# A change to a kernel

A Trainium2 kernel in raw Bass. Each change is traced through the code before it is run; then its result is given, and at the end why.

## The inputs

From the reference program:

~~~python
D_MODEL = 1024
BATCH = 1
SEQ = 512
DEPTH = 1
N_HEADS = 8
HEAD_DIM = 64
ATTN_WIDTH = N_HEADS * HEAD_DIM
IDX_HEADS = 4
IDX_DIM = 64
TOPK_MAX = 256
Q_BLOCK = 128
POOL_WINDOWS = (2, 4, 8, 16)
POOL_GROUPS = 4
POOL_GROUP_DIM = 128
POOL_WIDTH = POOL_GROUPS * POOL_GROUP_DIM
D_FF = 2816
CONV_WIDTH = 3
EPS = 1e-6
N_MOD = 6
IN_SIZES = (ATTN_WIDTH, ATTN_WIDTH, ATTN_WIDTH,
            IDX_HEADS * IDX_DIM, IDX_DIM, IDX_HEADS,
            POOL_WIDTH,
            D_MODEL, D_MODEL)
IN_TOTAL = sum(IN_SIZES)
kernel_name = "hybrid_dsa_pool_convffn_block"
_drawn_inputs = setup_inputs
def setup_inputs(seed: int = 0) -> dict:
    key = jax.random.key(seed)
    ks = jax.random.split(key, 20)
    f = jnp.float32
    D = D_MODEL
    nrm = lambda k, shape, fan: jax.random.normal(k, shape, f) * (fan ** -0.5)
    return {
        "x": jax.random.normal(ks[0], (BATCH, SEQ, D), f),
        "c": jax.random.normal(ks[1], (BATCH, D), f),
        "w_ada": nrm(ks[2], (DEPTH, D, N_MOD * D), D) * 0.5,
        "b_ada": jax.random.normal(ks[3], (DEPTH, N_MOD * D), f) * 0.02,
        "norm1_g": 1.0 + 0.05 * jax.random.normal(ks[4], (DEPTH, D), f),
        "w_in": nrm(ks[5], (DEPTH, D, IN_TOTAL), D),
        "q_norm_g": 1.0 + 0.05 * jax.random.normal(ks[6], (DEPTH, HEAD_DIM), f),
        "k_norm_g": 1.0 + 0.05 * jax.random.normal(ks[7], (DEPTH, HEAD_DIM), f),
        "w_attn_br": nrm(ks[8], (DEPTH, ATTN_WIDTH, D), ATTN_WIDTH),
        "w_pool_grp": nrm(ks[9], (DEPTH, POOL_GROUPS, POOL_GROUP_DIM, POOL_GROUP_DIM), POOL_GROUP_DIM),
        "pool_scale": 1.0 + 0.1 * jax.random.normal(ks[10], (DEPTH, POOL_WIDTH), f),
        "w_pool_br": nrm(ks[11], (DEPTH, POOL_WIDTH, D), POOL_WIDTH),
        "w_out": nrm(ks[12], (DEPTH, D, D), D),
        "norm2_g": 1.0 + 0.05 * jax.random.normal(ks[13], (DEPTH, D), f),
        "w_up": nrm(ks[14], (DEPTH, D, 2 * D_FF), D),
        "conv_w": nrm(ks[15], (DEPTH, CONV_WIDTH, 2 * D_FF), CONV_WIDTH),
        "conv_b": jax.random.normal(ks[16], (DEPTH, 2 * D_FF), f) * 0.02,
        "w_down": nrm(ks[17], (DEPTH, D_FF, D), D_FF),
    }
def setup_inputs(seed=0):
    import zlib
    import numpy as np
    out = dict(_drawn_inputs(seed))
    spreads = {}
    factors = {'norm1_g': 3.005,
     'q_norm_g': 8.0,
     'k_norm_g': 8.0,
     'pool_scale': 3.569,
     'norm2_g': 3.736,
     'conv_b': 8.0}
    for name, (base, spread) in spreads.items():
        noise = np.random.default_rng([zlib.crc32(name.encode()), seed]).standard_normal(out[name].shape)
        drawn = base * np.exp(spread * noise) if base else spread * noise
        out[name] = __import__('jax').numpy.asarray(drawn.astype(out[name].dtype))
    for name, factor in factors.items():
        out[name] = (out[name] * factor).astype(out[name].dtype)
    return out
~~~

## The kernel

This version passes the check below. Parts that the changes do not touch are left out, as marked.

~~~python
from contextlib import ExitStack
import concourse.bass as bass
from concourse import mybir
F32 = mybir.dt.float32
F32R = mybir.dt.float32r
ALU = mybir.AluOpType
ACT = mybir.ActivationFunctionType
AX_X = mybir.AxisListType.X
P = 128
S, D, FF = 512, 1024, 2816
H, HD = 8, 64
IH = 4
TOPK = 128
TAPS = 3
EPS = 1e-6
NT = S // P
KD = D // P
KA = H * HD // P
KF = FF // P
NPAIR = H // 2
WINDOWS = (2, 4, 8, 16)
PAD = 16
WU = KD * P
C_Q, C_K, C_V, C_QI, C_KI = 0, 512, 1024, 1536, 1792
C_U = C_KI + HD + IH
C_GA, C_GP = C_U + 512, C_U + 512 + D
V_ADA, V_NORM1, V_NORM2, V_POOL, V_Q, V_K, V_END = 0, 48, 56, 64, 68, 69, 70
BIG = 1e32
FUTURE = -3.0e38
TAKEN = -3.4e38
TAKEN_BELOW = -3.2e38
NSTAGE = 3
NRING = 3
NBANK = 3
def slope(h):
    return 2.0 ** (-8.0 * (h + 1) / H)
def offset(i):
    return i * (i + 1) // 2 * P
NPAIRS = offset(NT)
STEPS = NT * H
SLOTS = STEPS + 4
ORDER = (0, 3, 1, 2)
FILLERS = tuple((kind, m + n) for kind, m in (("gp", 2), ("pb", 0), ("gp", 4), ("pb", 2), ("gp", 6), ("pb", 4),
                                              ("pb", 6), ("ga", 0), ("ga", 2)) for n in range(2))
MC, WC = 480, NT * 2 * H
ROW_LOADS = 11
# ... lines 47 to 53 stand in the diff
    "qi": ("in", C_QI, KD, "dve", 2), "kw": ("in", C_KI, KD, "dve", 1), "q": ("in", C_Q, KD, "dve", 2),
    "u": ("in", C_U, KD, "act", 2), "v": ("in", C_V, KD, "act", 2), "k": ("in", C_K, KD, "act", 2),
    "gp": ("in", C_GP, KD, "act", 2), "ga": ("in", C_GA, KD, "act", 2), "pb": ("pb", 0, KA, "dve", 4),
    "ab": ("ab", 0, KA, "dve", 4), "wo": ("out", 0, KD, "dve", 2),
}
class Schedule:
    def __init__(self):
        self.items = []
        self.last_use = []
        self.open = {}
        self.units = []
        self.item_of = []
        self.unit = {}
        self.chunk = {}
        self.bank = []
        self.before = []
        self.drains = []
        self.mods = KD
    def mod(self, j, q):
        self.items.append(("mod", j, q))
        self.mods += 2
        self.last_use.append(("mod", self.mods))
    def stage(self, w, columns, k0, k1, chunks):
        self.items.append(("w", w, columns, k0, k1, chunks))
        self.last_use.append(None)
        return len(self.items) - 1
    def split(self, item, part, name=None):
        self.units.append((self.items[item][4] - self.items[item][3], part))
        self.item_of.append(item)
        self.last_use[item] = ("unit", len(self.units))
        if name is not None:
            self.unit[name] = len(self.units) - 1
    def opens(self, name, drain):
        n = len(self.chunk)
        banks = NBANK - 1 if name in FILLERS else NBANK
        b = (self.bank[-1] + 1) % banks if n else 0
        self.before.append(max((k for k in range(n) if self.bank[k] == b), default=None))
        self.bank.append(b)
        self.chunk[name] = n
        self.drains.append(drain)
    def product(self, kind, m):
        if kind == "mg":
            self.units.append((1, m))
            self.item_of.append(None)
            self.unit[kind, m] = len(self.units) - 1
# ... lines 99 to 105 left out
def schedule():
# ... lines 107 to 113 left out
    for n, name in enumerate(FILLERS):
# ... lines 115 to 139 left out
def build_layer(nc, x, c, w_ada, b_ada, norm1_g, w_in, q_norm_g, k_norm_g, w_attn_br, w_pool_grp, pool_scale,
                w_pool_br, w_out, norm2_g, w_up, conv_w, conv_b, w_down, out):
    sch = schedule()
    drained_count = []
    so_far = {"act": 0, "dve": 0}
    for who in sch.drains:
        so_far[who] += 1
        drained_count.append((who, so_far[who]))
# ... lines 148 to 157 left out
    with ExitStack() as ctx:
        at = [nc.sbuf_base + (-nc.sbuf_base) % 32]
        def place(name, shape, dt, where=None):
# ... lines 161 to 163 left out
            if where is None:
# ... lines 165 to 180 left out
        stat = place("stat", [P, 3, NT * 2 * H], F32)
        tstat = place("tstat", [P, 4, NT], F32)
        alibi = place("alibi", [P, NT * H], F32)
        wi = place("wi", [P, NT * IH], F32)
        top8 = place("top8", [P, NT, 8], F32)
        smax = place("smax", [P, STEPS], F32)
        sbias = place("sbias", [P, STEPS], F32)
        ssum = place("ssum", [P, STEPS], F32)
        sinv = place("sinv", [P, STEPS], F32)
        hT_at = at[0]
        hT = place("hT", [P, 2, KD, S], F32R)
# ... lines 192 to 204 left out
        qT = arena("qT", [P, 2, KA, S], F32R, 0)
        kT = arena("kT", [P, 2, KA, S], F32R, 16)
        vS = arena("vS", [P, NT, 2, H, HD], F32R, 32)
# ... lines 208 to 211 left out
        qiT = arena("qiT", [P, 2, 2, S], F32R, 64)
        kiT = arena("kiT", [P, 2, S], F32R, 72)
# ... lines 214 to 244 left out
        banks = [ctx.enter_context(nc.psum_tensor(f"bank{n}", [P, S], F32)) for n in range(8)]
        SC, PT, OB = banks[3:5], banks[5:7], banks[7]
        HEADS = (OB, banks[2])
        def sem(name):
            return ctx.enter_context(nc.semaphore(name))
# ... lines 250 to 263 left out
        drained = {"act": sem("drained_act"), "dve": sem("drained_dve")}
# ... lines 265 to 294 left out
        kn_ok = sem("kn_ok")
        k_hi = sem("k_hi")
        k_lo = sem("k_lo")
        part_hi = sem("part_hi")
        wi_t = sem("wi_t")
        wi_row = sem("wi_row")
        wi_ok = sem("wi_ok")
        i_dot = sem("i_dot")
        i_relu = sem("i_relu")
        i_sum = sem("i_sum")
        sel_ok = sem("sel_ok")
        v_t = sem("v_t")
        v_hi = sem("v_hi")
        v_lo = sem("v_lo")
        w_step = sem("w_step")
        w_ok = sem("w_ok")
        pad_ok = sem("pad_ok")
        p_ok = sem("p_ok")
        p_hi = sem("p_hi")
        p_lo = sem("p_lo")
        linear = sem("linear")
        score = sem("score")
        logit_ok = sem("logit_ok")
        bias_ok = sem("bias_ok")
        exp_ok = sem("exp_ok")
        prob_ok = sem("prob_ok")
        prob_t = sem("prob_t")
# ... lines 322 to 329 stand in the diff
        x2_sq = sem("x2_sq")
        x2_add = sem("x2_add")
        x2_sum = sem("x2_sum")
        y_tap = sem("y_tap")
        silu_ok = sem("silu_ok")
        g_ok = sem("g_ok")
        gu_hi = sem("gu_hi")
        gu_lo = sem("gu_lo")
        out_t = sem("out_t")
        out_ok = sem("out_ok")
        class Progress:
            def __init__(self, eng, step):
                self.eng, self.step, self.n, self.last = eng, step, {}, None
            def did(self, ins, signal=None):
                signal = self.step if signal is None else signal
                self.n[id(signal)] = self.n.get(id(signal), 0) + 1
                ins.then_inc(signal, 1)
                self.last = (signal, self.n[id(signal)])
                return self.last
            def settle(self, mark=None):
                signal, n = mark or self.last
                self.eng.wait_ge(signal, n)
        def bank(name):
            return banks[sch.bank[sch.chunk[name]]]
        def await_chunk(eng, name):
            eng.wait_ge(used, sch.unit[name] + 1)
        def await_drained(eng, name):
            who, n = drained_count[sch.chunk[name]]
            eng.wait_ge(drained[who], n)
        def await_bank(eng, name):
            before = sch.before[sch.chunk[name]]
            if before is not None:
                who, n = drained_count[before]
                eng.wait_ge(drained[who], n)
# ... lines 364 to 370 left out
        def unit_source(n):
            nk, part = sch.units[n]
            item = sch.item_of[n]
            if item is None:
# ... lines 375 to 385 left out
        def _(sp):
            def load_item(n):
                item = sch.items[n]
                if n >= NSTAGE:
                    kind, count = sch.last_use[n - NSTAGE]
                    sp.wait_ge({"mod": mod_sum, "unit": low}[kind], count)
# ... lines 392 to 426 left out
            for r, src in ((V_Q, q_norm_g), (V_K, k_norm_g)):
                for half in range(2):
                    sp.dma_start(rows[r:r + 1, 0, half * HD:(half + 1) * HD], src).then_inc(rows_in, 16)
# ... lines 430 to 440 left out
            for n, item in enumerate(sch.items):
                if item[:3] == ("w", "up", (3 * P, FF + 3 * P)):
                    sp.wait_ge(used, sch.unit["wo", KD - 1] + 1)
# ... lines 444 to 452 left out
        def _(pool):
# ... lines 454 to 466 left out
            pool.affine_select(out=halves[:, 0:1], in_=halves[:, 0:1], compare_op=ALU.is_gt, fill=0.0, base=HD,
                               pattern=[[0, 1]], channel_multiplier=-1).then_inc(consts, 1)
            pool.affine_select(out=halves[:, 1:2], in_=halves[:, 1:2], compare_op=ALU.is_ge, fill=0.0, base=-HD,
# ... lines 470 to 483 left out
            def window_sums(g):
                pool.wait_ge(drained["act"], drained_count[sch.chunk["u", g]][1])
# ... lines 486 to 491 left out
                while have < WINDOWS[g]:
                    if have > 1:
                        pool.wait_ge(w_step, adds[0])
                    dst = wsum[0] if src is not wsum[0] else wsum[1]
# ... lines 496 to 508 left out
            def k_low(m):
                pool.wait_ge(k_hi, m + 1)
                pool.tensor_tensor(kT[:, 1, m, :], kraw[:, m, :], kT[:, 0, m, :].bitcast(F32),
                                   ALU.subtract).then_inc(k_lo, 1)
            def through(name):
                low_parts(sch.unit[name] + 1)
            def mod_rows(j, q):
                item = sch.items.index(("mod", j, q))
                await_item(pool, item)
                if q == 0:
                    pool.wait_ge(used, sch.unit["mg", KA - 2] + 1)
# ... lines 520 to 552 left out
            for n, name in enumerate(FILLERS):
# ... lines 554 to 556 left out
            for m in range(1, KD - 1):
                low_parts(min(sch.unit["wo", m] + 3, sch.unit["wo", KD - 1] + 1))
# ... lines 559 to 564 left out
        def _(act):
            me = Progress(act, act_step)
            made = [0]
            def high_parts(upto):
                while made[0] < min(upto, len(sch.units)):
                    n = made[0]
                    if sch.item_of[n] is None:
# ... lines 572 to 577 left out
                    me.did(act.activation(unit_split(n, 0), unit_source(n), ACT.Copy), high)
                    made[0] += 1
            def chunk(name):
                await_chunk(act, name)
                high_parts(sch.unit[name] + 1 + NRING)
            def store_copy(m):
# ... lines 584 to 586 left out
                me.did(act.activation(ost[:, m % 2, :, :], PT[m % 2][:, :].rearrange("p (t f) -> p t f", t=NT),
                                      ACT.Copy), out_ok)
# ... lines 589 to 596 left out
            for k in range(KD):
                if k % 2 == 0:
                    act.wait_ge(x_t, k + 1)
                    me.did(act.activation(xT[:, k, :], (SC + PT)[k % 4][:, :], ACT.Copy), x_kept[0])
            act.wait_ge(mean_ok, 1)
            me.did(act.activation(tstat[:, 2, :], tstat[:, 1, :], ACT.Sqrt), root_ok)
            for half in range(2):
                act.wait_ge(mod_first, 1)
                me.did(act.activation(mrow[:, half * S:(half + 1) * S], banks[half][0:1, :], ACT.Copy), mod_row)
            high_parts(NRING)
            def h_high(which, shift):
                act.wait_ge(mod_ok, shift + (2 if shift == 0 else 1))
                for k in range(KD):
                    act.wait_ge(n_ok, which * KD + k + 1)
                    me.did(act.activation(hT[:, 0, k, :], nrm[:, k % 2, :], ACT.Identity,
                                          bias=mod[:, shift * KD + k:shift * KD + k + 1]), h_hi)
            h_high(0, 0)
            for m in range(2):
                chunk(("qi", m))
                me.did(act.activation(qiT[:, 0, m, :], bank(("qi", m))[:, :], ACT.Copy), part_hi)
            chunk(("kw", 0))
            b = bank(("kw", 0))
            me.did(act.activation(wiT[0:IH, :], b[HD:HD + IH, :], ACT.Copy), wi_row)
            me.did(act.activation(kiT[0:HD, 0, :], b[0:HD, :], ACT.Copy), part_hi)
            me.did(act.activation(kiT[HD:P, 0, :], b[0:HD, :], ACT.Copy), part_hi)
            def index_relu(n):
                i = n // IH + 1
                act.wait_ge(i_dot, n + 1)
                if n >= 2:
                    act.wait_ge(i_sum, n - 1)
                me.did(act.activation(relu[:, n % 2, 0:(i + 1) * P], SC[n % 2][:, 0:(i + 1) * P], ACT.Relu,
                                      scale=HD ** -0.5), i_relu)
# ... lines 629 to 632 left out
            for m in range(KA):
                for k in index_steps(m)[:3]:
                    index_relu(k)
                chunk(("q", m))
                squared(m, ("q", m))
                me.did(act.activation(qT[:, 0, m, :], bank(("q", m))[:, :], ACT.Copy, scale=qgain[:, 0:1]), part_hi)
                for k in index_steps(m)[3:]:
                    index_relu(k)
            def v_high(m):
                act.wait_ge(v_t, m + 1)
                me.did(act.activation(vS[:, :, 0, 2 * m:2 * m + 2, :],
                                      PT[m % 2][:, :].rearrange("p (t h d) -> p t h d", t=NT, h=2), ACT.Copy), v_hi)
            def v_raw(m):
                chunk(("v", m))
                if m >= 2:
                    act.wait_ge(v_t, m - 1)
                me.did(act.activation(vraw[:, m % 2, :], bank(("v", m))[:, :], ACT.Copy), drained["act"])
            def mixed(g):
                name = ("mg", g)
                chunk(name)
                me.did(act.activation(mix[:, 0, g, :], bank(name)[:, :], ACT.Copy,
                                      scale=vec[:, V_POOL + g:V_POOL + g + 1]), part_hi)
            def k_spread(m):
                src = stat[:, 2, :].rearrange("p (t h) -> p t h", h=2 * H)[:, :, H + 2 * m:H + 2 * m + 2]
                if m == 0:
                    act.wait_ge(qk_inv, 1)
                me.did(act.activation(kroot[:, m, :].rearrange("p (t h d) -> p t h d", t=NT, h=2),
                                      src.unsqueeze(3).to_broadcast([P, NT, 2, HD]), ACT.Copy), kroot_ok)
            def k_high(m):
                act.wait_ge(kn_ok, m + 1)
                me.did(act.activation(kT[:, 0, m, :], kraw[:, m, :], ACT.Copy), k_hi)
            def u_raw(g):
                chunk(("u", g))
                if g >= 2:
                    act.wait_ge(p_ok, g - 1)
                me.did(act.activation(u[g % 2][:, PAD:PAD + S], bank(("u", g))[:, :], ACT.Copy), drained["act"])
            def pooled_high(g):
                act.wait_ge(p_ok, g + 1)
                if g >= 2:
                    act.wait_ge(used, sch.unit["mg", g - 2] + 1)
                me.did(act.activation(pooled[g % 2][:, 0, :], pmean[g % 2][:, :], ACT.Copy), p_hi)
            def k_raw(m):
                chunk(("k", m))
                squared(KA + m, ("k", m))
                me.did(act.activation(kraw[:, m, :], bank(("k", m))[:, :], ACT.Copy), drained["act"])
            def pool_gate(m):
                chunk(("gp", m))
                me.did(act.activation(ypool[:, m, :], bank(("gp", m))[:, :], ACT.Tanh, scale=0.5), drained["act"])
# ... lines 681 to 704 left out
            me.did(act.activation(stat[:, 1, :], stat[:, 0, :], ACT.Sqrt), qk_root)
            for m in range(KA):
                k_spread(m)
            pool_gate(0)
            k_high(0)
            mixed(KA - 1)
            k_high(1)
            def alibi_terms(t):
                h, i = step_of(t)
                n = (i + 1) * P
                if t == 0:
                    act.wait_ge(sel_ok, NT - 1)
                if t >= 2:
                    act.wait_ge(exp_ok, t - 1)
                me.did(act.activation(logit[:, t % 2, 0:n], dsel[:, offset(i):offset(i + 1)], ACT.Copy,
                                      scale=alibi[:, i * H + h:i * H + h + 1]), linear)
            alibi_terms(0)
            k_high(2)
            k_high(3)
            pool_gate(1)
            def gate(n):
                chunk(("ga", n))
                if n == 0:
                    act.wait_ge(used, sch.unit["pb", KD - 1] + 1)
                if n >= 4:
# ... lines 730 to 739 stand in the diff
                    h, i = step_of(t)
                    n = (i + 1) * P
                    act.wait_ge(bias_ok, t + 1)
                    if t >= 2:
                        act.wait_ge(prob_t, t - 1)
                    r = i * 2 * H + h
                    me.did(act.activation(prob[:, t % 2, 0:n], logit[:, t % 2, 0:n], ACT.Exp,
                                          bias=sbias[:, t:t + 1], scale=stat[:, 2, r:r + 1],
                                          accum_out=ssum[:, t:t + 1]), exp_ok)
                if 2 <= t < STEPS + 2:
                    n = (step_of(t - 2)[1] + 1) * P
                    act.wait_ge(prob_t, t - 1)
                    if t >= 4:
                        act.wait_ge(pv_ok, t - 3)
                    me.did(act.activation(pT[:, t % 2, 0, 0:n], PT[t % 2][:, 0:n], ACT.Copy), pt_hi)
                if t and filler(t - 1)[1] == "low":
                    kind, m = filler(t - 1)[0]
                    if kind == "gp":
                        pool_gate(m)
                    if kind == "ga":
                        gate(m)
                    if kind == "pb":
                        chunk((kind, m))
            gate(3)
            def load_mid(n):
                j, q = divmod(n, KD // 2)
                if n == 0:
                    act.wait_ge(exp_ok, STEPS)
                if n == 1:
                    act.wait_ge(used, sch.unit["pb", KD - 1] + 1)
# ... lines 770 to 773 left out
            def merged_high(m):
                act.wait_ge(m_ok, m + 1)
                me.did(act.activation(merged[:, 0, m, :], msum[:, m % 2, :], ACT.Copy, scale=0.5), m_hi)
            load_mid(0)
            load_mid(1)
            for m in range(0, KD, 2):
                for n in (m, m + 1):
                    chunk(("ab", n))
# ... lines 782 to 787 left out
            for m in range(KD):
                chunk(("wo", m))
# ... lines 790 to 802 left out
            def last_tap(kind, m, y):
                col = m if kind == "ua" else KF + m
                chunk((kind, m))
# ... lines 806 to 808 left out
            def gu_high(m):
                act.wait_ge(g_ok, m + 1)
                me.did(act.activation(guT[:, 0, m, :], ya[:, m % 2, :], ACT.Copy), gu_hi)
# ... lines 812 to 821 left out
            for m in range(0, KD, 2):
                for n in range(sch.unit["dn", m] - 4, sch.unit["dn", m] + 2):
                    act.wait_ge(used, n + 1)
                    high_parts(n + 1 + NRING)
                    if m and n == sch.unit["dn", m] - 2:
# ... lines 827 to 831 left out
        def _(dve):
# ... lines 833 to 835 left out
            def vectors():
# ... lines 837 to 841 left out
                me.did(dve.tensor_scalar(qgain[:, :], vec[:, V_Q:V_Q + 1], HD ** -0.5, None, ALU.mult), vecs)
                dve.wait_ge(consts, 11)
                me.did(dve.reciprocal(invn[:, :], invn[:, :]))
            def mod_row_of(j, k):
                q, r = divmod(k, 2)
# ... lines 847 to 899 left out
            def norm(which, shift):
                dve.wait_ge(root_b, which + 1)
                me.settle()
                def low_part(k):
                    dve.wait_ge(h_hi, which * KD + k + 1)
                    me.did(dve.scalar_tensor_tensor(
                        out=hT[:, 1, k, :], in0=nrm[:, k % 2, :], scalar=mod[:, shift * KD + k:shift * KD + k + 1],
                        in1=hT[:, 0, k, :].bitcast(F32), op0=ALU.add, op1=ALU.subtract), h_lo)
                for k in range(KD):
                    if k >= 2:
                        dve.wait_ge(h_lo, which * KD + k - 1)
                    me.did(dve.scalar_tensor_tensor(out=nrm[:, k % 2, :], in0=xT[:, k, :], scalar=gs[:, which, k:k + 1],
                                                    in1=SC[0][:, :], op0=ALU.mult, op1=ALU.mult), n_ok)
# ... lines 913 to 916 left out
            for k in range(1, KD, 2):
                dve.wait_ge(x_t, k + 1)
                me.did(copy_of(xT[:, k, :], (SC + PT)[k % 4][:, :]), x_kept[1])
# ... lines 920 to 930 left out
            def low_of(out_ap, full, hi, signal):
                me.did(dve.tensor_tensor(out_ap, full, hi.bitcast(F32), ALU.subtract), signal)
            for m in range(2):
                dve.wait_ge(part_hi, m + 1)
                low_of(qiT[:, 1, m, :], bank(("qi", m))[:, :], qiT[:, 0, m, :], drained["dve"])
            dve.wait_ge(part_hi, 4)
            b = bank(("kw", 0))
            me.did(dve.tensor_tensor(kiT[HD:P, 1, :], b[0:HD, :], kiT[0:HD, 0, :].bitcast(F32), ALU.subtract))
            low_of(kiT[0:HD, 1, :], b[0:HD, :], kiT[0:HD, 0, :], drained["dve"])
# ... lines 940 to 943 left out
            def index_sum(n):
                i, h = n // IH + 1, n % IH
                acc = row_of(iscore, i)
                dve.wait_ge(i_relu, n + 1)
# ... lines 948 to 969 left out
            for n in range(KA):
                for k in index_steps(n)[:3]:
                    index_sum(k)
                dve.wait_ge(part_hi, 4 + n + 1)
                me.did(dve.scalar_tensor_tensor(out=qT[:, 1, n, :], in0=bank(("q", n))[:, :], scalar=qgain[:, 0:1],
                                                in1=qT[:, 0, n, :].bitcast(F32), op0=ALU.mult, op1=ALU.subtract),
                       drained["dve"])
                for k in index_steps(n)[3:]:
                    index_sum(k)
            def v_low(m):
                dve.wait_ge(v_hi, m + 1)
                low_of(vS[:, :, 1, 2 * m:2 * m + 2, :], PT[m % 2][:, :].rearrange("p (t h d) -> p t h d", t=NT, h=2),
                       vS[:, :, 0, 2 * m:2 * m + 2, :], v_lo)
            def mixed(g):
                dve.wait_ge(part_hi, 4 + KA + g + 1)
                me.did(dve.scalar_tensor_tensor(out=mix[:, 1, g, :], in0=bank(("mg", g))[:, :],
                                                scalar=vec[:, V_POOL + g:V_POOL + g + 1],
                                                in1=mix[:, 0, g, :].bitcast(F32),
                                                op0=ALU.mult, op1=ALU.subtract), drained["dve"])
# ... lines 989 to 1002 left out
            def k_normed(m):
                dve.wait_ge(kroot_t, m + 1)
                me.did(dve.scalar_tensor_tensor(out=kraw[:, m, :], in0=kraw[:, m, :], scalar=vec[:, V_K:V_K + 1],
                                                in1=(SC + PT)[m][:, :], op0=ALU.mult, op1=ALU.mult), kn_ok)
# ... lines 1007 to 1032 left out
            me.did(dve.tensor_scalar(stat[:, 0, :], OB[:, 0:NT * 2 * H], 1.0 / HD, EPS, ALU.mult, ALU.add), qk_mean)
            dve.wait_ge(qk_root, 1)
            me.did(dve.reciprocal(stat[:, 2, :], stat[:, 1, :]), qk_inv)
            for h in range(H):
                me.did(dve.tensor_scalar(alibi[:, :].rearrange("p (t h) -> p h t", h=H)[:, h, :],
                                         stat[:, 1, :].rearrange("p (t h) -> p h t", h=2 * H)[:, h, :],
                                         -slope(h), None, ALU.mult))
            k_normed(0)
            mixed(KA - 1)
            k_normed(1)
            k_normed(2)
            k_normed(3)
            for t in range(SLOTS):
                if t < STEPS:
                    h, i = step_of(t)
                    n = (i + 1) * P
                    dve.wait_ge(linear, t + 1)
                    dve.wait_ge(score, t + 1)
                    me.did(dve.tensor_tensor_reduce(logit[:, t % 2, 0:n], logit[:, t % 2, 0:n], SC[t % 2][:, 0:n],
                                                    1.0, TAKEN, ALU.add, ALU.max, smax[:, t:t + 1]), logit_ok)
                    me.settle()
                    r = i * 2 * H + h
                    me.did(dve.tensor_scalar(sbias[:, t:t + 1], smax[:, t:t + 1], stat[:, 2, r:r + 1], -1.0,
                                             ALU.mult, ALU.mult), bias_ok)
                if 1 <= t < STEPS + 1:
                    n = (step_of(t - 1)[1] + 1) * P
                    dve.wait_ge(exp_ok, t)
                    me.did(dve.reciprocal(sinv[:, t - 1:t], ssum[:, t - 1:t]))
                    me.settle()
                    me.did(dve.tensor_scalar(prob[:, (t - 1) % 2, 0:n], prob[:, (t - 1) % 2, 0:n],
                                             sinv[:, t - 1:t], None, ALU.mult), prob_ok)
                if 2 <= t < STEPS + 2:
# ... lines 1065 to 1074 stand in the diff
                    await_chunk(dve, name)
                    dve.wait_ge(drained["act"], drained_count[sch.chunk["gp", m]][1])
                    me.did(dve.scalar_tensor_tensor(out=ypool[:, m, :], in0=ypool[:, m, :], scalar=1.0,
                                                    in1=bank(name)[:, :], op0=ALU.add, op1=ALU.mult),
                           drained["dve"])
            mod_vector(2)
            def merged_low(m):
                dve.wait_ge(m_hi, m + 1)
                me.did(dve.scalar_tensor_tensor(out=merged[:, 1, m, :], in0=msum[:, m % 2, :], scalar=0.5,
                                                in1=merged[:, 0, m, :].bitcast(F32), op0=ALU.mult, op1=ALU.subtract),
                       m_lo)
            for m in range(KD):
                if m:
                    merged_low(m - 1)
                await_chunk(dve, ("ab", m))
                dve.wait_ge(drained["act"], drained_count[sch.chunk["ga", m]][1])
                if m >= 2:
                    dve.wait_ge(m_lo, m - 1)
                me.did(dve.scalar_tensor_tensor(out=msum[:, m % 2, :], in0=tga[:, m % 4, :], scalar=1.0,
                                                in1=bank(("ab", m))[:, :], op0=ALU.add, op1=ALU.mult), drained["dve"])
                me.settle()
                me.did(dve.tensor_tensor(msum[:, m % 2, :], msum[:, m % 2, :], ypool[:, m, :], ALU.add), m_ok)
                if m in (1, 3):
                    mod_rows(3, m // 2)
            merged_low(KD - 1)
            mod_rows(3, 2)
            for m in range(KD):
                await_chunk(dve, ("wo", m))
                me.did(dve.scalar_tensor_tensor(out=xT[:, m, :], in0=bank(("wo", m))[:, :],
                                                scalar=mod[:, 2 * KD + m:2 * KD + m + 1], in1=xT[:, m, :],
                                                op0=ALU.mult, op1=ALU.add), drained["dve"])
# ... lines 1106 to 1118 left out
            def first_taps(kind, m, y):
                col = m if kind == "ua" else KF + m
                dve.wait_ge(y_tap, 2 * m + (1 if kind == "ua" else 2))
                for back in (1, 2):
# ... lines 1123 to 1125 left out
                    me.did(dve.scalar_tensor_tensor(out=y[:, m % 2, back:], in0=bank((kind, m))[:, 0:S - back],
                                                    scalar=w, in1=y[:, m % 2, back:], op0=ALU.mult, op1=ALU.add),
                           drained["dve"] if back == 2 else None)
            def gu_low(m):
                dve.wait_ge(gu_hi, m + 1)
                low_of(guT[:, 1, m, :], ya[:, m % 2, :], guT[:, 0, m, :], gu_lo)
# ... lines 1132 to 1144 left out
            for m in range(KD):
                await_chunk(dve, ("dn", m))
                me.did(dve.scalar_tensor_tensor(out=xT[:, m, :], in0=bank(("dn", m))[:, :],
                                                scalar=mod[:, 5 * KD + m:5 * KD + m + 1], in1=xT[:, m, :],
                                                op0=ALU.mult, op1=ALU.add), drained["dve"])
        @block.tensor
        def _(pe):
            def high_products(n, out_bank, rhs, k0=0, first=True, ks=None):
                hi = unit_split(n, 0)
                pe.wait_ge(high, n + 1)
                for k in ks or range(sch.units[n][0]):
                    for part in range(2):
                        pe.matmul(out_bank[:, :], hi[:, k, :], rhs[:, part, k0 + k, :],
                                  start=first and k == 0 and part == 0, stop=False)
            def low_products(n, out_bank, rhs, k0=0, last=True, ks=None):
                nk = sch.units[n][0]
                lo = unit_split(n, 1)
                pe.wait_ge(low, n + 1)
                for k in ks or range(nk):
                    mm = pe.matmul(out_bank[:, :], lo[:, k, :], rhs[:, 0, k0 + k, :], start=False,
                                   stop=last and k == nk - 1)
                    if k == nk - 1:
                        mm.then_inc(used, 1)
            def product(name, rhs):
                await_bank(pe, name)
                high_products(sch.unit[name], bank(name), rhs)
                low_products(sch.unit[name], bank(name), rhs)
            def first_products(names, which, lag):
                for name in names:
                    await_bank(pe, name)
                    pe.wait_ge(high, sch.unit[name] + 1)
                for k in range(KD + lag):
                    if k < KD:
                        for part, made in enumerate((h_hi, h_lo)):
                            pe.wait_ge(made, which * KD + k + 1)
                            for name in names:
                                pe.matmul(bank(name)[:, :], unit_split(sch.unit[name], 0)[:, k, :], hT[:, part, k, :],
                                          start=k == 0 and part == 0, stop=False)
                    if k >= lag:
                        for name in names:
                            pe.wait_ge(low, sch.unit[name] + 1)
                            mm = pe.matmul(bank(name)[:, :], unit_split(sch.unit[name], 1)[:, k - lag, :],
                                           hT[:, 0, k - lag, :], start=False, stop=k == KD + lag - 1)
                            if k == KD + lag - 1:
                                mm.then_inc(used, 1)
# ... lines 1190 to 1193 left out
            for k in range(KD):
                if k >= 4:
                    pe.wait_ge(x_kept[k % 2], (k - 4) // 2 + 1)
                for t in range(NT):
                    mm = pe.transpose((SC + PT)[k % 4][:, t * P:(t + 1) * P], xn[:, t, k * P:(k + 1) * P],
                                      ident[:, :])
                mm.then_inc(x_t, 1)
            def spread_roots(which):
                pe.wait_ge(diag_ok, NT * (which + 1))
                for t in range(NT):
                    mm = pe.matmul(SC[0][:, t * P:(t + 1) * P], ones[:, :], diag[:, t, :], start=True, stop=True)
                mm.then_inc(root_b, 1)
# ... lines 1206 to 1208 left out
            def row_products(q, rows_q, out_banks):
                for k in (2 * q, 2 * q + 1):
                    for half in range(2):
                        mm = pe.matmul(out_banks[half][0:1, :], csil[:, k:k + 1],
                                       rows_q[:, k % 2, half * S:(half + 1) * S], start=k == 0, stop=k == KD - 1)
                if q == KD // 2 - 1:
                    mm.then_inc(mod_first, 1)
            def row_turn(row, out_bank, n):
                pe.wait_ge(mod_row, 2 * n)
                for k in range(KD):
                    mm = pe.matmul(out_bank[:, k:k + 1], row[:, k * P:(k + 1) * P], ones[0:1, 0:1],
                                   start=True, stop=True)
                mm.then_inc(mod_turn, 1)
            def mod_columns(j):
# ... lines 1223 to 1228 left out
                for k in range(KD):
                    mm = pe.matmul(out_bank[:, MC + k:MC + k + 1], macc[:, k * P:(k + 1) * P], ones[:, 0:1],
                                   start=True, stop=True)
                mm.then_inc(mod_col, 1)
            pe.wait_ge(x_kept[0], KD // 2)
            pe.wait_ge(c_silu, 1)
            pe.wait_ge(ada_in[0][0], 16)
            row_products(0, ada_first[0][0], banks[0:2])
            pe.wait_ge(rows_in, 16 * ROW_LOADS)
            pe.transpose(OB[:, 0:V_END], rows[0:V_END, 0, :], ident[0:V_END, 0:V_END])
            pe.transpose(OB[:, P:2 * P], rows[:, 1, :], ident[:, :])
            left = (TAPS + 1) * 2 * KF - P
            pe.transpose(OB[:, 2 * P:2 * P + left], rows[0:left, 2, :], ident[0:left, 0:left]).then_inc(rows_t, 1)
            spread_roots(0)
            for q in range(1, KD // 2):
                pe.wait_ge(ada_in[q][0], 16)
                row_products(q, ada_first[q][0], banks[0:2])
            mod_columns(1)
            row_turn(mrow, banks[2], 1)
            pe.wait_ge(mod_ok, 2)
            first_products((("qi", 0), ("qi", 1)), 0, 2)
            product(("kw", 0), hT)
            def wi_turn():
                pe.wait_ge(wi_row, 1)
                for t in range(NT):
                    mm = pe.transpose(OB[:, WC + t * IH:WC + (t + 1) * IH], wiT[0:IH, t * P:(t + 1) * P],
# ... lines 1255 to 1271 stand in the diff
                    pe.wait_ge(wi_ok, 1)
                for t in range(NT):
# ... lines 1274 to 1291 stand in the diff
                if m >= 2:
                    pe.wait_ge(v_lo, m - 1)
                for t in range(NT):
                    mm = pe.transpose(PT[m % 2][:, t * P:(t + 1) * P], vraw[:, m % 2, t * P:(t + 1) * P], ident[:, :])
                mm.then_inc(v_t, 1)
            def k_turn(m):
                pe.wait_ge(kroot_ok, m + 1)
                if m >= 2:
                    pe.wait_ge(v_lo, m + 1)
                for t in range(NT):
                    mm = pe.transpose((SC + PT)[m][:, t * P:(t + 1) * P], kroot[:, m, t * P:(t + 1) * P], ident[:, :])
                mm.then_inc(kroot_t, 1)
            def group(g):
                pe.wait_ge(p_lo, g + 1)
                product(("mg", g), pooled[g % 2][:, :, :].rearrange("p a (k n) -> p a k n", k=1))
            product(("u", 0), hT)
            squares(KA - 1)
            for g in range(1, KA):
                product(("u", g), hT)
            product(("v", 0), hT)
            for m in range(1, KA):
                product(("v", m), hT)
                v_turn(m - 1)
            product(("k", 0), hT)
            v_turn(KA - 1)
            for m in range(1, KA):
                group(m - 1)
                product(("k", m), hT)
                squares(KA + m - 1)
            await_bank(pe, ("gp", 0))
            high_products(sch.unit["gp", 0], bank(("gp", 0)), hT)
            squares(2 * KA - 1)
            low_products(sch.unit["gp", 0], bank(("gp", 0)), hT)
            group(KA - 1)
            k_turn(0)
            k_turn(1)
            await_bank(pe, ("gp", 1))
            high_products(sch.unit["gp", 1], bank(("gp", 1)), hT)
            k_turn(2)
# ... lines 1331 to 1349 stand in the diff
                    if t < 4:
                        pe.wait_ge(kn_ok, t + 1)
                    else:
                        pe.wait_ge(pt_lo, t - 3)
                    for j in range(i + 1):
                        mm = pe.transpose(PT[t % 2][:, j * P:(j + 1) * P], prob[:, t % 2, j * P:(j + 1) * P],
                                          ident[:, :])
                    mm.then_inc(prob_t, 1)
                if filler(t):
                    name, part = filler(t)
                    if part == "high":
                        await_bank(pe, name)
                    (high_products if part == "high" else low_products)(
                        sch.unit[name], bank(name), mix if name[0] == "pb" else hT)
# ... lines 1364 to 1385 stand in the diff
                if m + 4 < KD:
                    for n in (m + 4, m + 5):
                        product(("ga", n), hT)
            def token_squares(part):
                if part == 0:
                    pe.wait_ge(x2_add, KD - 2)
                    src = sqsum[:, :]
                else:
                    pe.wait_ge(x2_sq, KD)
                    src = sq2[:, (KD - 1) % 2, :]
                for t in range(NT):
                    mm = pe.matmul(OB[:, part * NT + t:part * NT + t + 1], src[:, t * P:(t + 1) * P], ones[:, 0:1],
                                   start=True, stop=True)
                mm.then_inc(x2_sum, 1)
            first = ("wo", 0)
            await_bank(pe, first)
            for ks in (range(KD - 1), range(KD - 1, KD)):
                pe.wait_ge(m_lo, ks.stop)
                high_products(sch.unit[first], bank(first), merged, ks=ks)
                low_products(sch.unit[first], bank(first), merged, ks=ks)
            for m in range(1, KD - 1):
                product(("wo", m), merged)
                if m == 1:
                    mod_columns(3)
            mod_columns(4)
            final = ("wo", KD - 1)
            await_bank(pe, final)
            high_products(sch.unit[final], bank(final), merged)
            token_squares(0)
            low_products(sch.unit[final], bank(final), merged)
            keep_clock(6, qT[:, 0, 0, 0:P], qT[:, 0, 1, :])
            token_squares(1)
            keep_clock(6, qT[:, 0, 0, 0:P], qT[:, 0, 1, :])
            spread_roots(1)
            keep_clock(6, qT[:, 0, 0, 0:P], qT[:, 0, 1, :])
            for m in range(KF):
                if m == 0:
                    first_products((("ua", 0), ("ub", 0)), 1, 0)
                else:
                    product(("ua", m), hT)
                    product(("ub", m), hT)
                if m == 4 + KD:
                    mod_columns(5)
            def out_turn(m):
                pe.wait_ge(drained["dve"], drained_count[sch.chunk["dn", m]][1])
                if m >= 2:
                    pe.wait_ge(out_ok, m - 1)
                for t in range(NT):
                    mm = pe.transpose(PT[m % 2][:, t * P:(t + 1) * P], xT[:, m, t * P:(t + 1) * P], ident[:, :])
                mm.then_inc(out_t, 1)
            for m in range(0, KD, 2):
                n = sch.unit["dn", m] - 4
                for k0 in range(0, KF, KD):
                    pe.wait_ge(gu_lo, min(k0 + KD, KF))
                    for half in range(2):
                        if k0 == 0:
                            await_bank(pe, ("dn", m + half))
                        high_products(n, bank(("dn", m + half)), guT, k0, k0 == 0)
                        low_products(n, bank(("dn", m + half)), guT, k0, k0 + KD >= KF)
# ... lines 1445 to 1471 left out
~~~

## The check

Each version is built for the chip and then run in the instruction-level simulator with its race detector on. The run must end, and the outputs must be finite and agree with the reference within bounds. A version can fail by a data race, a semaphore race, a deadlock, NaN or inf, wrong values, a read of memory that it has not written, or a refusal by the build. The simulator fills memory that was never written with NaN and refuses most reads of bytes that still belong to an earlier tile.

## Change 1, to the kernel above

~~~diff
--- before.py
+++ after.py
@@ -47,7 +47,11 @@
 def index_steps(n):
     return range(IH * (n - 1), IH * n) if n else ()
 def step_of(t):
-    return t // NT ^ 1, ORDER[t % NT]
+    pair, r = divmod(t, 2 * NT)
+    return 2 * pair + r % 2, ORDER[r // 2]
+def finished(t):
+    pair, e = divmod(t - 2 * NT - 2, 2 * NT)
+    return (pair, e) if pair >= 0 and e < 2 else None
 def filler(t):
     return FILLERS[t // 2], "low" if t % 2 else "high"
 SOURCES = {
@@ -322,8 +326,8 @@
         pt_hi = sem("pt_hi")
         pt_lo = sem("pt_lo")
         pv_ok = sem("pv_ok")
-        pair_hi = sem("pair_hi")
-        pair_lo = sem("pair_lo")
+        head_hi = sem("head_hi")
+        head_lo = sem("head_lo")
         m_ok = sem("m_ok")
         m_hi = sem("m_hi")
         m_lo = sem("m_lo")
@@ -730,10 +734,10 @@
                     act.wait_ge(m_ok, n - 3)
                 me.did(act.activation(tga[:, n % 4, :], bank(("ga", n))[:, :], ACT.Tanh, scale=0.5), drained["act"])
             for t in range(SLOTS):
-                if t >= 11 and t % (2 * NT) == 3:
-                    m = t // (2 * NT) - 1
-                    act.wait_ge(pv_ok, 2 * NT * (m + 1))
-                    me.did(act.activation(qT[:, 0, m, :], HEADS[m % 2][:, :], ACT.Copy), pair_hi)
+                if finished(t) is not None:
+                    m, e = finished(t)
+                    act.wait_ge(pv_ok, t - 2)
+                    me.did(act.activation(qT[e * HD:(e + 1) * HD, 0, m, :], HEADS[e][0:HD, :], ACT.Copy), head_hi)
                 if t < STEPS:
                     if t + 1 < STEPS:
                         alibi_terms(t + 1)
@@ -1065,10 +1069,11 @@
                     n = (step_of(t - 2)[1] + 1) * P
                     dve.wait_ge(pt_hi, t - 1)
                     low_of(pT[:, t % 2, 1, 0:n], PT[t % 2][:, 0:n], pT[:, t % 2, 0, 0:n], pt_lo)
-                if t >= 11 and t % (2 * NT) == 3:
-                    m = t // (2 * NT) - 1
-                    dve.wait_ge(pair_hi, m + 1)
-                    low_of(qT[:, 1, m, :], HEADS[m % 2][:, :], qT[:, 0, m, :], pair_lo)
+                if finished(t) is not None:
+                    m, e = finished(t)
+                    r = slice(e * HD, (e + 1) * HD)
+                    dve.wait_ge(head_hi, 2 * m + e + 1)
+                    low_of(qT[r, 1, m, :], HEADS[e][0:HD, :], qT[r, 0, m, :], head_lo)
                 if t and filler(t - 1)[1] == "low" and filler(t - 1)[0][0] == "pb":
                     name = filler(t - 1)[0]
                     m = name[1]
@@ -1255,17 +1260,19 @@
                                       ident[0:IH, 0:IH])
                 mm.then_inc(wi_t, 1)
             THREE = ((0, 0), (0, 1), (1, 0))
-            def index_dot(n):
+            def index_dots(n):
                 i, h = n // IH + 1, n % IH
                 if n == 0:
                     await_drained(pe, ("kw", 0))
-                if n >= 2:
-                    pe.wait_ge(i_relu, n - 1)
-                r = slice((h % 2) * HD, (h % 2 + 1) * HD)
+                else:
+                    pe.wait_ge(i_relu, n)
                 for a, b in THREE:
-                    mm = pe.matmul(SC[n % 2][:, 0:(i + 1) * P], qiT[r, a, h // 2, i * P:(i + 1) * P],
-                                   kiT[r, b, 0:(i + 1) * P], start=(a, b) == (0, 0), stop=a == 1)
-                mm.then_inc(i_dot, 1)
+                    for e in range(2):
+                        r = slice(e * HD, (e + 1) * HD)
+                        mm = pe.matmul(SC[e][:, 0:(i + 1) * P], qiT[r, a, h // 2, i * P:(i + 1) * P],
+                                       kiT[r, b, 0:(i + 1) * P], start=(a, b) == (0, 0), stop=a == 1)
+                        if a == 1:
+                            mm.then_inc(i_dot, 1)
             def squares(n):
                 pe.wait_ge(sq_ok, n + 1)
                 if n == 0:
@@ -1274,18 +1281,16 @@
                     mm = pe.matmul(OB[:, t * 2 * H + 2 * n:t * 2 * H + 2 * n + 2], sq[:, n % 2, t * P:(t + 1) * P],
                                    halves[:, :], start=True, stop=True)
                 mm.then_inc(sq_used, 1)
-            def halves_of(products, name, steps):
-                for n in range(2):
-                    products(sch.unit[name], bank(name), hT, ks=range(n * KD // 2, (n + 1) * KD // 2))
-                    index_dot(steps[n])
             for n in range(KA):
                 if n == 0:
                     product(("q", n), hT)
                     wi_turn()
                 else:
                     await_bank(pe, ("q", n))
-                    halves_of(high_products, ("q", n), index_steps(n)[:2])
-                    halves_of(low_products, ("q", n), index_steps(n)[2:])
+                    high_products(sch.unit["q", n], bank(("q", n)), hT)
+                    index_dots(index_steps(n)[0])
+                    low_products(sch.unit["q", n], bank(("q", n)), hT)
+                    index_dots(index_steps(n)[2])
                     squares(n - 1)
             def v_turn(m):
                 pe.wait_ge(drained["act"], drained_count[sch.chunk["v", m]][1])
@@ -1331,19 +1336,21 @@
             k_turn(3)
             low_products(sch.unit["gp", 1], bank(("gp", 1)), hT)
             for t in range(SLOTS):
-                if t < STEPS:
+                if t < STEPS and t % 2 == 0:
                     h, i = step_of(t)
-                    r = slice((h % 2) * HD, (h % 2 + 1) * HD)
                     if t % (2 * NT) == 0:
                         pe.wait_ge(k_lo, h // 2 + 1)
-                    if t < 2:
-                        pe.wait_ge(kn_ok, t + 1)
+                    if t == 0:
+                        pe.wait_ge(kn_ok, 2)
                     else:
-                        pe.wait_ge(logit_ok, t - 1)
+                        pe.wait_ge(logit_ok, t)
                     for a, b in THREE:
-                        mm = pe.matmul(SC[t % 2][:, 0:(i + 1) * P], qT[r, a, h // 2, i * P:(i + 1) * P],
-                                       kT[r, b, h // 2, 0:(i + 1) * P], start=(a, b) == (0, 0), stop=a == 1)
-                    mm.then_inc(score, 1)
+                        for e in range(2):
+                            r = slice(e * HD, (e + 1) * HD)
+                            mm = pe.matmul(SC[e][:, 0:(i + 1) * P], qT[r, a, h // 2, i * P:(i + 1) * P],
+                                           kT[r, b, h // 2, 0:(i + 1) * P], start=(a, b) == (0, 0), stop=a == 1)
+                            if a == 1:
+                                mm.then_inc(score, 1)
                 if 2 <= t < STEPS + 2:
                     i = step_of(t - 2)[1]
                     pe.wait_ge(prob_ok, t - 1)
@@ -1364,22 +1371,19 @@
                 if 3 <= t < STEPS + 3:
                     h, i = step_of(t - 3)
                     pe.wait_ge(pt_lo, t - 2)
-                    pair, m = h // 2, P if h % 2 else HD
-                    if (t - 3) % (2 * NT) == 0:
-                        if pair == 1:
-                            who, n = drained_count[max(k for k in range(sch.chunk[FILLERS[0]]) if sch.bank[k] == 2)]
-                            pe.wait_ge(drained[who], n)
-                        if pair > 1:
-                            pe.wait_ge(pair_lo, pair - 1)
+                    if t - 3 == 1:
+                        who, n = drained_count[max(k for k in range(sch.chunk[FILLERS[0]]) if sch.bank[k] == 2)]
+                        pe.wait_ge(drained[who], n)
+                    if (t - 3) % (2 * NT) < 2 and h >= 2:
+                        pe.wait_ge(head_lo, h - 1)
                     for j in range(i + 1):
                         for a, b in THREE:
-                            v = vS[:, j, a, 2 * pair:2 * pair + 2, :].rearrange("p h d -> p (h d)")
-                            mm = pe.matmul(HEADS[pair % 2][0:m, i * P:(i + 1) * P], v[:, 0:m],
+                            mm = pe.matmul(HEADS[h % 2][0:HD, i * P:(i + 1) * P], vS[:, j, a, h, :],
                                            pT[:, (t - 1) % 2, b, j * P:(j + 1) * P],
                                            start=j == 0 and (a, b) == (0, 0), stop=j == i and a == 1)
                     mm.then_inc(pv_ok, 1)
             mod_columns(2)
-            pe.wait_ge(pair_lo, NPAIR)
+            pe.wait_ge(head_lo, H)
             for m in range(0, KD, 2):
                 for n in (m, m + 1):
                     product(("ab", n), qT)
~~~

### Trace

1. The hunks in order.
   - `step_of` interleaves two heads. `finished(t)` is new.
   - `pair_hi`/`pair_lo` become `head_hi`/`head_lo`.
   - The ACT slot loop copies one head from `HEADS[e][0:HD]` into half of `qT[:, 0, m]`.
   - The DVE slot loop makes the matching low half.
   - `index_dots` issues two heads at once into SC[0] and SC[1].
   - `halves_of` goes, and index products follow whole high and low products.
   - The score loop issues two steps at even t.
   - The PV loop writes 64 rows per head, with new bank waits, and the tail waits `head_lo` 8.

2. `step_of`, with NT=4, H=8, STEPS=32. t=0 gives (0,0), t=1 (1,0), t=2 (0,3), t=3 (1,3), t=8 (2,0), t=31 (7,2). Each head meets all four values of i. Both members of a pair share i, so the single width in the paired score products is right. At t=2 the widest row is read; `alibi_terms(0)` has already waited `sel_ok` 3, which precedes it on ACT. The new order leaves nothing unready there.

3. `index_dots`: n is 0, 2, 4, ..., called with index_steps(n)[0] and [2]. Are both SC banks free? `pe.wait_ge(i_relu, n)` means relus 0..n-1 have read SC, which covers both previous uses. Within a call, e=0 gets its increment before e=1, so `i_dot` n+1 marks SC[0] and n+2 marks SC[1]. The heads use qiT partitions 0:64 and 64:128, the same h//2, and i is shared because n is even. Different row tiles write different banks, which the Trainium skill's PSUM page permits; only one bank shared by row tiles collides.
   Can it stall? ACT does relus n, n+1, n+2 before `chunk(("q", m))`. The third needs the second call, which follows the low product and needs only relus n and n+1. No cycle.

4. Scores. At t=0 `kn_ok` 2 says DVE has read k_turn's banks 0 and 1, which are SC[0] and SC[1]. At t=2 `logit_ok` 2 says steps 0 and 1 have been read; at t=30 `logit_ok` 30. For t=8, `k_lo` 2 covers pair 1. `score` rises to t+1 and t+2, with e=0 first, which matches DVE's `score, t + 1`. DVE slot 9 needs score 10, given in PE slot 8. Closed.

5. PV banks. HEADS = (OB, banks[2]), picked by h%2. At t-3==1 the PE waits for the last drain of a bank-2 chunk before the fillers; `opens` gives fillers only banks 0 and 1. OB was last read by DVE's `stat` operation, before `kn_ok` 1 on the same in-order engine; PE waits `kn_ok` 2 at t=0. Output is [0:64, 128 columns], and each i group finishes before the next `start`, so clearing bits in the bank costs no open sum. The lhsT `vS[:, j, a, h, :]` is [128, 64], legal for 64 output rows.

6. Reuse of HEADS between pairs. Step 8, h=2: the PE in slot 11 waits `head_lo` 1. Step 9, h=3, slot 12: `head_lo` 2. `head_lo` 1 comes from DVE slot 10, after `head_hi` 1 from ACT slot 10, after `pv_ok` 8. PE reaches `pv_ok` 8 in slot 10 (step 7). This is ordered and free of a cycle.
   For e=1, ACT slot 11 waits `pv_ok` 9, which is step 8 on the other bank, in PE slot 11. That PE slot needs only `head_lo` 1 and `pt_lo` 9, given in DVE slot 10 after ACT's `pt_hi` 9 in slot 10. It asks for one step more than head 1 needs, but it is met in the middle of the run.

7. The copies. ACT writes qT[64:128] from PSUM rows 0:64, the same move that kiT[HD:P] makes. DVE takes one PSUM input at partition 0 and one SBUF input at 64; it has only one SBUF tensor input, so the two-SBUF-input quadrant rule does not apply. The `head_hi` count 2m+e+1 agrees: t=10 gives 1, t=11 gives 2, t=34 gives 7, t=35 gives 8. Is qT[.., m] still read by scores of that pair? The copy waits for PV of the pair, which follows its scores. No race.

8. The last trip. `SLOTS = STEPS + 4` is 36, so t runs to 35. `finished(34)` is divmod(24, 8) = (3, 0); `finished(35)` is divmod(25, 8) = (3, 1), which is not None. The wait is `act.wait_ge(pv_ok, t - 2)`: 32 at t=34 and 33 at t=35. How many increments are there? The PE does `mm.then_inc(pv_ok, 1)` once for each t with `3 <= t < STEPS + 3`, that is t=3..34, 32 increments. Step 6 found that the wait at e=1 leans on the next pair's first PV; for pair 3 there is no next pair.

9. Could another increment supply the 33rd? The PV loop is the only printed place that signals `pv_ok`, and no other loop runs steps. The removed code waited `2 * NT * (m + 1)` = 32 at t=35, which agrees with a total of 32. The constant therefore fits 32, and 33 exceeds it.

10. Consequence. ACT stops in slot 35 before `head_hi` 8. DVE slot 35 waits `head_hi` 8 and stops, so `head_lo` ends at 7. The PE may finish filler slot 35 but then waits at `pe.wait_ge(head_lo, H)`, 8. ACT also never issues `gate(3)` or anything after it. No engine can advance the counter.

11. Weighing. The index, score, bank and operand changes close with real waits, and no race or illegal operand shows before slot 35. The unmet wait is static and occurs on every schedule. The forecast is a hang, with ACT asking for `pv_ok` 33 where only 32 exist.

Verdict before the run: it deadlocks (chance of passing: 2 in 100).

### Result

The version deadlocked.

~~~text
DeadlockException: Deadlock detected!
simulate(): machine quiescent with 8 timeline(s) still parked — deadlock:
  Core 0: ACT is stuck at I-1484 (Activation, kernel.py:740): pv_ok (Sem190) is 32 and must be >= 33. Everything found on this core that adds to it has run; PE I-5198 (Matmult, kernel.py:1381) is the last in program order.
  Core 0: SP is stuck at I-210 (DMACopy, kernel.py:410): low (Sem126) is 45 and must be >= 49. PL I-565 (TensorTensor, kernel.py:484) would add 1, but comes 1 instruction after I-564, where PL is stuck; 85 more instructions would add to it.
  Core 0: PL is stuck at I-564 (EventSemaphore, just before kernel.py:484): high (Sem125) is 45 and must be >= 46. ACT I-1489 (Activation, kernel.py:582) would add 1, but comes 3 instructions after I-1484, where ACT is stuck; 85 more instructions would add to it.
  Core 0: DVE is stuck at I-2938 (TensorTensor, kernel.py:936): head_hi (Sem191) is 7 and must be >= 8. ACT I-1484 (Activation, kernel.py:740) would add 1, but ACT is stuck at it.
  Core 0: PE is stuck at I-5220 (EventSemaphore, just before kernel.py:1162): head_lo (Sem192) is 7 and must be >= 8. DVE I-2938 (TensorTensor, kernel.py:936) would add 1, but DVE is stuck at it.
~~~

## Trying a fix

Step 8 found it: ACT asks `pv_ok` 33 of 32, stalling DVE at `head_hi` 8 and PE at `head_lo` 8. Finishing steps 8m+6+e require `t - 3`. Likely same tail: `mod_columns(2)` writes a `HEADS` bank before `head_lo` proves its last reads, so that wait moves ahead.

~~~diff
--- before.py
+++ after.py
@@ -737,5 +737,5 @@
                 if finished(t) is not None:
                     m, e = finished(t)
-                    act.wait_ge(pv_ok, t - 2)
+                    act.wait_ge(pv_ok, t - 3)
                     me.did(act.activation(qT[e * HD:(e + 1) * HD, 0, m, :], HEADS[e][0:HD, :], ACT.Copy), head_hi)
                 if t < STEPS:
@@ -1383,6 +1383,6 @@
                                            start=j == 0 and (a, b) == (0, 0), stop=j == i and a == 1)
                     mm.then_inc(pv_ok, 1)
+            pe.wait_ge(head_lo, H)
             mod_columns(2)
-            pe.wait_ge(head_lo, H)
             for m in range(0, KD, 2):
                 for n in (m, m + 1):
~~~

At t=10 the copy now waits for 7 sums, at t=35 for 32, exactly each head's last step, and the next writer of that bank still waits `head_lo`. With the moved wait, `mod_columns(2)` follows DVE slot 35, which needs nothing from it, so no cycle appears. The remaining risk is a race or a wrong value in the tail, which the deadlock hid and whose lines are partly left out. Chance of passing: 86 in 100.

The patched version passed the check.

The run confirms that `t - 3` closes the fault in the simulator; the patched version was not run on a chip. It cures the fault, but the moved wait was not tested alone. The moved wait rests on a guess about the left-out lines of `mod_columns`, since the printed lines do not show which bank its `out_bank` is, and the deadlock message reports no race there. If `mod_columns(2)` writes neither bank of `HEADS`, holding it until `head_lo` 8 is more order than the kernel needs.

## Why change 1 failed

A wait for at least a count can be met only if that many increments are given without the wait itself having to pass first, and the copy needs to count no further than the last product it reads. The Trainium skill (TensorE page) says matmuls complete in program order, so the count of that product suffices. Before the change one copy per pair waited for the running total at the pair's last step. An unsatisfiable wait is a hang cause in the Trainium skill's hang page, so a chip would hang too (not run).

The trace in hindsight. The forecast was right. Step 8 decided it, step 9 confirmed it through the removed wait, and step 10 named the blocked ACT, DVE and PE waits.

One false step: step 6 says PE slot 11 "needs only `head_lo` 1 and `pt_lo` 9". The slot also runs `pe.wait_ge(prob_ok, t - 1)`, which is 10, and a filler's `low` wait. DVE gives `prob_ok` 10 in slot 10, so the conclusion stands. The patched version's pass agrees, for the simulator, with the trace on the reuse of `HEADS` between pairs, the index order and the paired scores. It does not show whether `mod_columns(2)` needed the later place.

To carry over. When the count of a semaphore wait is computed from a loop index, evaluate it in the last slot where it runs too, and compare it with the increments that can be given without that wait; a wait one too high can pass mid-run because the next group's work supplies the missing increment.
